# A change to a kernel

A Trainium2 kernel in Tile. Each change is traced through the code before it is run; then its result is given, and at the end why.

## The inputs

From the reference program:

~~~python
D_MODEL = 1024
BATCH = 1
SEQ = 2048
DEPTH = 1
ATT_HEADS = 16
ATT_KV_HEADS = 4
ATT_HEAD_DIM = 64
ATT_W = ATT_HEADS * ATT_HEAD_DIM
KV_W = ATT_KV_HEADS * ATT_HEAD_DIM
WINDOW = 128
BLOCK = 128
ROPE_THETA = 10000.0
SSD_HEADS = 8
SSD_HEAD_DIM = 64
SSD_W = SSD_HEADS * SSD_HEAD_DIM
SSD_GROUPS = 2
SSD_HPG = SSD_HEADS // SSD_GROUPS
SSD_STATE = 128
SSD_CONV = 5
CHUNK = 128
N_DIR = 2
XBC_W = SSD_W + 2 * SSD_GROUPS * SSD_STATE
MEM_LEN = 256
MEM_HEADS = 4
MEM_HEAD_DIM = 128
MEM_W = MEM_HEADS * MEM_HEAD_DIM
MIX_W = ATT_W + SSD_W + MEM_W
SPLIT_SIZES = (ATT_W, KV_W, KV_W, ATT_W, SSD_W, XBC_W, N_DIR * SSD_HEADS, MEM_W, MEM_W)
IN_W = ATT_W + 2 * KV_W + ATT_W + SSD_W + XBC_W + N_DIR * SSD_HEADS + 2 * MEM_W
EPS = 1e-6
kernel_name = "hymba_style_bidir_swa_ssd_memxattn_layer"
_drawn_inputs = setup_inputs
def setup_inputs(seed: int = 0) -> dict:
    key = jax.random.key(seed)
    ks = jax.random.split(key, 20)
    f32 = jnp.float32
    x = jax.random.normal(ks[0], (BATCH, SEQ, D_MODEL), f32)
    mem = jax.random.normal(ks[1], (BATCH, MEM_LEN, D_MODEL), f32)
    norm_mem_w = 1.0 + 0.02 * jax.random.normal(ks[2], (D_MODEL,), f32)
    norm_in_w = 1.0 + 0.02 * jax.random.normal(ks[3], (DEPTH, D_MODEL), f32)
    w_in = jax.random.normal(ks[4], (DEPTH, D_MODEL, IN_W), f32) * D_MODEL ** -0.5
    attn_sink = 0.5 * jax.random.normal(ks[5], (DEPTH, ATT_HEADS), f32)
    conv_w = jax.random.normal(ks[6], (DEPTH, SSD_CONV, XBC_W), f32) * SSD_CONV ** -0.5
    conv_b = 0.01 * jax.random.normal(ks[7], (DEPTH, XBC_W), f32)
    u = jax.random.uniform(ks[8], (DEPTH, N_DIR, SSD_HEADS), f32)
    dt0 = jnp.exp(u * (math.log(0.1) - math.log(0.001)) + math.log(0.001))
    dt_bias = dt0 + jnp.log(-jnp.expm1(-dt0))
    a_log = jnp.log(jax.random.uniform(ks[9], (DEPTH, N_DIR, SSD_HEADS), f32,
                                       minval=1.0, maxval=16.0))
    d_skip = 1.0 + 0.1 * jax.random.normal(ks[10], (DEPTH, SSD_HEADS), f32)
    ssd_norm_w = 1.0 + 0.02 * jax.random.normal(ks[11], (DEPTH, SSD_W), f32)
    w_mem_kv = jax.random.normal(ks[12], (DEPTH, D_MODEL, 2 * MEM_W), f32) * D_MODEL ** -0.5
    w_out = jax.random.normal(ks[13], (DEPTH, MIX_W, D_MODEL), f32) * MIX_W ** -0.5
    norm_out_w = 1.0 + 0.02 * jax.random.normal(ks[14], (D_MODEL,), f32)
    return {"x": x, "mem": mem, "norm_mem_w": norm_mem_w, "norm_in_w": norm_in_w,
            "w_in": w_in, "attn_sink": attn_sink, "conv_w": conv_w, "conv_b": conv_b,
            "dt_bias": dt_bias, "a_log": a_log, "d_skip": d_skip, "ssd_norm_w": ssd_norm_w,
            "w_mem_kv": w_mem_kv, "w_out": w_out, "norm_out_w": norm_out_w}
def setup_inputs(seed=0):
    import zlib
    import numpy as np
    out = dict(_drawn_inputs(seed))
    spreads = {}
    factors = {'norm_mem_w': 8.0,
     'norm_in_w': 4.575,
     'attn_sink': 8.0,
     'conv_b': 61.448,
     'd_skip': 28.024,
     'ssd_norm_w': 51.672,
     'norm_out_w': 8.258}
    for name, (base, spread) in spreads.items():
        noise = np.random.default_rng([zlib.crc32(name.encode()), seed]).standard_normal(out[name].shape)
        drawn = base * np.exp(spread * noise) if base else spread * noise
        out[name] = jnp.asarray(drawn.astype(out[name].dtype))
    for name, factor in factors.items():
        out[name] = (out[name] * factor).astype(out[name].dtype)
    return out
~~~

## The kernel

This version passes the check below. Parts that the changes do not touch are left out, as marked.

~~~python
from contextlib import ExitStack
import numpy as np
import concourse.bass as bass
import concourse.tile as tile
from concourse import mybir
from concourse.masks import make_identity
from concourse._compat import with_exitstack
F32 = mybir.dt.float32
F32R = mybir.dt.float32r
AF = mybir.ActivationFunctionType
ALU = mybir.AluOpType
PSUM = bass.MemoryType.PSUM
DRAM = bass.MemoryType.DRAM
P = 128
L = 2048
D = 1024
KT = D // P
NB = L // P
CH = 512
NPER = L // CH
NG = 4
NV = 272
MEM = 256
XW = CH + P
EPS = 1e-6
NEG = -1.0e30
WO1 = 9
WO_K = (0, 1, 2, 3, 12, 13, 14, 15, 8, 9, 10, 11, 4, 5, 6, 7)
T_K, T_XBC, T_Z, T_QM, T_GM = 16, 18, 26, 30, 34
def as32(ap):
    return ap.bitcast(F32)
def as32r(ap):
    return ap.bitcast(F32R)
@with_exitstack
def layer(ctx: ExitStack, tc: tile.TileContext, a: dict):
    nc = tc.nc
    def pool(name, bufs=1, space=None, stack=ctx, side="left"):
        kw = {} if space is None else {"space": space}
        return stack.enter_context(tc.tile_pool(name=name, bufs=bufs, side=side,
                                                reuse_waits="pool" if space == DRAM else "tile", **kw))
    const = pool("const")
    dram = pool("dram", space=DRAM)
# ... lines 43 to 46 left out
    sp = pool("sp")
    rx = ExitStack()
    st_ = pool("st_", stack=rx, side="right")
    wsp = pool("wsp", 3)
    wx = ExitStack()
    xhl = pool("xhl", 8, stack=wx)
    misc = pool("misc", 1, stack=wx)
    k_d = dram.tile([2, P, 2, L], F32, name="k_d")
    q_d = [dram.tile([2, P, 2, CH], F32, name=f"q_d{i}") for i in range(2)]
    xn_d = dram.tile([KT, P, L], F32, name="xn_d")
    xbc_d = dram.tile([8, P, L], F32, name="xbc_d")
    z_d = dram.tile([4, P, L], F32, name="z_d")
    y_d = dram.tile([4, P, L], F32, name="y_d")
    st_d = dram.tile([NB, 2, P, 512], F32, name="st_d")
    hb_d = dram.tile([NB, P, 512], F32, name="hb_d")
    f_d = dram.tile([NB * 16, P], F32, name="f_d")
    ef_d = dram.tile([NB * 16, P], F32, name="ef_d")
    mk_d = dram.tile([4, P, 2 * MEM], F32, name="mk_d")
    v_d = dram.tile([NB, P, 256], F32, name="v_d")
    mv_d = dram.tile([2, 2, P, 512], F32, name="mv_d")
    xr_d = dram.tile([NB, P, D], F32, name="xr_d")
    mix_d = dram.tile([16, P, L], F32, name="mix_d")
    turn = {"s": 0, "t": 0, "o": 0}
    until = {"s": [0.0] * 2, "t": [0.0] * 2, "o": [0.0]}
    def bank(pl, name):
        if name in turn:
            until[name][turn[name] % len(until[name])] = clock[0] + 3.0
            turn[name] += 1
        return pl.tile([P, 512], F32, name=name)
    def slot(name, n=1):
        while True:
            u = until[name]
            t = max(u[(turn[name] + i) % len(u)] for i in range(n))
            if t <= clock[0]:
                return
            yield max(t - clock[0], 0.1)
    def reads(name, us, back=1):
        u = until[name]
        u[(turn[name] - back) % len(u)] = clock[0] + us
    tc_order = ctx.enter_context(tc.manual_schedule(engines={mybir.EngineType.PE}))
    clock = [0.0]
    queues = {"att": [], "mem": [], "ssd": [], "inc": [], "fwd": []}
    limits = {"att": 3, "mem": 1, "ssd": 1, "inc": 1, "fwd": 1}
    active = {k: [] for k in queues}
    held = {"pm": 8, "pt": 3, "kst": 2}
    class Task:
        def __init__(self, gen):
            self.gen, self.ready, self.done = gen, 0.0, False
    def spawn(kind, gen):
        t = Task(gen)
        queues[kind].append(t)
        return t
    def advance(kind, t):
        try:
            t.ready = next(t.gen) + clock[0]
        except StopIteration:
            t.done = True
            active[kind].remove(t)
    def tick():
        for kind, q in queues.items():
            for t in list(active[kind]):
                if t.ready <= clock[0]:
                    advance(kind, t)
            while q and len(active[kind]) < limits[kind]:
                t = q.pop(0)
                active[kind].append(t)
                advance(kind, t)
    def idle(until):
        while clock[0] < until:
            tick()
            later = [t.ready for ts in active.values() for t in ts if t.ready > clock[0]]
            now = any(t.ready <= clock[0] for ts in active.values() for t in ts)
            if not now:
                clock[0] = min(later + [until])
    def need(*tasks):
        while not all(t.done for t in tasks):
            idle(clock[0] + 0.1)
    def main(gen):
        while True:
            try:
                next(gen)
            except StopIteration as e:
                return e.value
            tick()
    def take(what, n):
        while held[what] < n:
            yield 0.5
        held[what] -= n
    def mm(out, lhsT, rhs, start, stop):
        n = rhs.free_size()
        if rhs.dtype == F32R:
            clock[0] += 0.212 if n <= 160 else max(n, 256) * 0.000422
        else:
            clock[0] += max(n, 128) * 0.00167 * (0.5 if lhsT.free_size() <= 64 else 1.0)
        nc.tensor.matmul(out, lhsT=lhsT, rhs=rhs, start=start, stop=stop)
    def tr(out, in_):
        clock[0] += 0.11
        nc.tensor.transpose(out, in_, ident)
    def split3(out, pairs, start=True, stop=True):
        n = len(pairs)
        for i, (sh, sl, mh, ml) in enumerate(pairs):
            mm(out, sh, mh, start and i == 0, False)
            mm(out, sh, ml, False, False)
            mm(out, sl, mh, False, stop and i == n - 1)
            if i % 2:
                yield
    def split(hi, lo, x, eng=None):
        nc.scalar.copy(hi, x)
        (eng or nc.vector).tensor_tensor(lo, x, as32(hi), ALU.subtract)
    def load_w(src):
        n = src.shape[-1]
        with tc.high_priority(offset=400):
            ws = wsp.tile([P, D], F32, name="ws", bufs=2)
            nc.sync.dma_start(ws[:, :n], src)
            wh = wsp.tile([P, D], F32R, name="wh")
            wl = wsp.tile([P, D], F32R, name="wl")
            split(wh[:, :n], wl[:, :n], ws[:, :n])
        return wh, wl
    def proj(w, xs, o, n):
        ps = bank(ps_pj, "pj")
        yield from split3(ps[:, :n], [(w[0][:, k * P:(k + 1) * P], w[1][:, k * P:(k + 1) * P], xs[0][k][:, o:o + n],
                            xs[1][k][:, o:o + n]) for k in range(KT)])
        return ps[:, :n]
    def projs(parts, xs, n):
        pss = [bank(ps_pj, "pj") for _ in parts]
        for k in range(KT):
            for ps, (w, o) in zip(pss, parts):
                yield from split3(ps[:, :n], [(w[0][:, k * P:(k + 1) * P], w[1][:, k * P:(k + 1) * P],
                                               xs[0][k][:, o:o + n], xs[1][k][:, o:o + n])], k == 0, k == KT - 1)
            yield
        return [ps[:, :n] for ps in pss]
    def gate(ps, out):
        th = misc.tile([P, XW], F32, name="th", bufs=2)
        n = ps.shape[-1]
        nc.scalar.activation(th[:, :n], ps, AF.Tanh, scale=0.5)
        nc.vector.scalar_tensor_tensor(out, th[:, :n], 1.0, ps, ALU.add, ALU.mult)
    def rope(pa, pb, tab):
        n = tab.shape[-1]
        small = 2 * n <= XW
        def half(name):
            if small:
                return misc.tile([P, XW], F32, name="xp", bufs=4)[:, :2 * n].rearrange("p (j t) -> p j t", j=2)
            return misc.tile([P, 2, CH], F32, name=name)[:, :, :n]
# ... lines 190 to 193 left out
        hi = as32r(half("rt1"))
        split(hi, as32r(t), t)
        return hi, as32r(t)
    ident = const.tile([P, P], F32, name="ident")
    make_identity(nc, ident)
    ones = const.tile([P, P], F32, name="ones")
    nc.vector.memset(ones, 1.0)
    tri_le = const.tile([P, P], F32, name="tri_le")
    nc.gpsimd.affine_select(tri_le, ones, pattern=[[1, P]], compare_op=ALU.is_ge, fill=0.0,
                            base=0, channel_multiplier=-1)
    tri_ge = const.tile([P, P], F32, name="tri_ge")
    nc.gpsimd.affine_select(tri_ge, ones, pattern=[[-1, P]], compare_op=ALU.is_ge, fill=0.0,
                            base=0, channel_multiplier=1)
    band = const.tile([P, 3 * P], F32, name="band")
# ... lines 208 to 212 left out
    neghalf = const.tile([P, 8], F32, name="neghalf")
    nc.vector.memset(neghalf, -0.5)
    nw = const.tile([P, KT], F32, name="nw")
    nwm = const.tile([P, KT], F32, name="nwm")
    cw = const.tile([P, 8, 5], F32, name="cw")
    cb = const.tile([P, 8], F32, name="cb")
    dsk = const.tile([P, 4], F32, name="dsk")
    snw = const.tile([P, 4], F32, name="snw")
    sink = const.tile([P, 16], F32, name="sink")
    sink8 = const.tile([P, 16], F32, name="sink8")
    dtb = const.tile([P, 16], F32, name="dtb")
    aneg = const.tile([P, 16], F32, name="aneg")
    dcy = const.tile([P, NB, 2, 8], F32, name="dcy")
    head = const.tile([P, 8, 4], F32, name="head")
# ... lines 227 to 239 left out
    def rstd_cols(src, nblk):
        ss = misc.tile([P, 8], F32, name="ss", bufs=2)
        s2 = misc.tile([P, 2, 8], F32, name="s2")
        for b in range(nblk):
            for j in range(2):
                xn = misc.tile([P, XW], F32, name="cu", bufs=3)[:, :CH]
                nc.sync.dma_start(xn, src[b * P:(b + 1) * P, j * CH:(j + 1) * CH])
                nc.scalar.activation(xn, xn, AF.Square, accum_out=s2[:, j, b:b + 1])
        nc.vector.tensor_tensor(ss[:, :nblk], s2[:, 0, :nblk], s2[:, 1, :nblk], ALU.add)
        nc.vector.tensor_scalar(ss[:, :nblk], ss[:, :nblk], 1.0 / D, EPS, ALU.mult, ALU.add)
        nc.gpsimd.tensor_tensor(ss[:, :nblk], ss[:, :nblk], neghalf[:, :nblk], ALU.pow)
        return ss
    def diag(cols, n):
        dg = misc.tile([P, XW], F32, name="th", bufs=2)
        for b in range(n):
            nc.vector.tensor_scalar(dg[:, b * P:(b + 1) * P], ident, cols[:, b:b + 1], None, ALU.mult)
        return dg
    def rows_bc(dg, n, out):
        for b in range(0, n, 4):
            m = min(4, n - b) * P
            ps = bank(ps_s, "s")
            mm(ps[:, :m], ones, dg[:, b * P:b * P + m], True, True)
            nc.scalar.copy(out[:, b * P:b * P + m], ps[:, :m])
    def window(c):
        s = max(CH * c - P, 0)
        e = L if c == NPER - 1 else CH * (c + 1) - P
        return s, e
    def cols_x(c):
        s, _ = window(c)
        w = CH * (c + 1) - s
        return rstd_cols(a["x"][s:s + w, :], w // P)
    def diag_x(c, cols):
        return diag(cols, (CH * (c + 1) - window(c)[0]) // P)
    def rows_x(c, dg):
        w = CH * (c + 1) - window(c)[0]
        rb = misc.tile([P, XW], F32, name="cu", bufs=3)
        rows_bc(dg, w // P, rb)
        return rb
    def norm_x(c, rb):
        s, _ = window(c)
        w = CH * (c + 1) - s
        for kt in range(KT):
            x32 = misc.tile([P, XW], F32, name="xp", bufs=4)[:, :w]
            nc.sync.dma_start(x32, a["xT"][kt * P:(kt + 1) * P, s:s + w])
            nc.vector.scalar_tensor_tensor(x32, x32, nw[:, kt:kt + 1], rb[:, :w], ALU.mult, ALU.mult)
            nc.sync.dma_start(xn_d[kt, :, s:s + w], x32)
    def prep_x(c, rb=None, raw=None):
        s, _ = window(c)
        w = CH * (c + 1) - s
        hs, ls = [], []
        for kt in range(KT):
            x32 = misc.tile([P, XW], F32, name="xp", bufs=4)[:, :w]
            if raw is None:
                nc.sync.dma_start(x32, xn_d[kt, :, s:s + w])
            else:
                nc.vector.scalar_tensor_tensor(x32, raw[kt], nw[:, kt:kt + 1], rb[:, :w], ALU.mult, ALU.mult)
            xh = xhl.tile([P, XW], F32R, name="xh")
            xl = xhl.tile([P, XW], F32R, name="xl")
            split(xh[:, :w], xl[:, :w], x32)
            hs.append(xh)
            ls.append(xl)
        return hs, ls
    def tables(t0, n):
        tab = misc.tile([P, 3, CH], F32, name="tab")[:, :, :n]
        nc.sync.dma_start(tab, a["trig"][:, :, t0:t0 + n])
        return tab
    dts = {}
    def keys(c, xs):
        s, e = window(c)
        wa, wb = load_w(a["w_in"][T_K]), load_w(a["w_in"][T_K + 1])
        n = e - s if e - s <= CH else (e - s) // 2
        pas = yield from projs([(wa, o) for o in range(0, e - s, n)], xs, n)
        for o, pa in zip(range(0, e - s, n), pas):
            tab = tables(s + o, n)
            pb = yield from proj(wb, xs, o, n)
            for w, t in enumerate(rope(pa, pb, tab)):
                nc.sync.dma_start(k_d[w, :, :, s + o:s + o + n], as32(t))
    def values(c, xs):
        s, e = window(c)
        nb = (e - s) // P
        if "task" in dts:
            need(dts["task"])
        wv = [load_w(a["w_v"][:, j * NV:min(j + 3, KT) * NV]) for j in (0, 3, 6)]
        raw = misc.tile([P, 5, 16], F32, name="dtraw")[:, :nb]
        for b in range(nb):
            ps = bank(ps_pj, "pj")
            tl = slice(b * P, (b + 1) * P)
            yield from split3(ps[:, :NV], [(xs[0][k][:, tl], xs[1][k][:, tl], wv[k // 3][0][:, (k % 3) * NV:(k % 3 + 1) * NV],
                                 wv[k // 3][1][:, (k % 3) * NV:(k % 3 + 1) * NV]) for k in range(KT)])
            if b % 2 == 0:
                m = min(2, nb - b)
                v = misc.tile([P, XW], F32, name="cu", bufs=3)[:, :m * 256].rearrange("p (m d) -> p m d", m=m)
            nc.scalar.mul(v[:, b % 2], ps[:, :256], 0.5)
            if b % 2 == m - 1:
                nc.sync.dma_start(v_d[s // P + b - m + 1:s // P + b + 1].rearrange("b p d -> p b d"), v)
            nc.scalar.copy(raw[:, b, :], ps[:, 256:NV])
        dts["task"] = spawn("ssd", steps(s, nb, raw))
    def steps(s, nb, raw):
        yield 1.0
        dt, fc, win = (sp.tile([P, 5, 2, 8], F32, name=nm, bufs=3)[:, :nb] for nm in ("dt", "fc", "win"))
        for b in range(nb):
            dts[s // P + b] = (dt[:, b], fc[:, b], win[:, b])
        q = misc.tile([P, 5, 16], F32, name="dq")[:, :nb]
# ... lines 343 to 380 left out
        fr = misc.tile([P, 2, 2 * P], F32, name="gm")[:, :, :P]
# ... lines 382 to 386 left out
    def conv(c, xs, i):
        s, e = window(c)
        w = e - s
        wt = load_w(a["w_in"][T_XBC + i])
        raw = misc.tile([P, XW + 6], F32, name="raw", bufs=2)
        n = w if w <= CH else w // 2
        for o in range(0, w, n):
            ps = yield from proj(wt, xs, o, n)
            nc.scalar.copy(raw[:, 2 + o:2 + o + n], ps)
        if e == L:
            nc.vector.memset(raw[:, 2 + w:4 + w], 0.0)
        else:
            nc.vector.tensor_copy(raw[:, 2 + w:6 + w], head[:, i])
        o0, o1 = (s + 2 if s else 0), min(e + 2, L)
        if s:
            nc.vector.tensor_copy(head[:, i], raw[:, 2:6])
        else:
            nc.vector.memset(raw[:, 0:2], 0.0)
        cnt, r0 = o1 - o0, o0 - s
        u = misc.tile([P, XW], F32, name="cu", bufs=3)[:, :cnt]
        th = misc.tile([P, XW], F32, name="th", bufs=2)[:, :cnt]
        nc.scalar.activation(u, raw[:, r0:r0 + cnt], AF.Identity, bias=cb[:, i:i + 1], scale=cw[:, i, 0:1])
        for k in range(1, 5):
            nc.vector.scalar_tensor_tensor(u, raw[:, r0 + k:r0 + k + cnt], cw[:, i, k:k + 1], u, ALU.mult, ALU.add)
        nc.scalar.activation(th, u, AF.Tanh)
        nc.vector.scalar_tensor_tensor(u, th, 1.0, u, ALU.add, ALU.mult)
        nc.sync.dma_start(xbc_d[i, :, o0:o1], u)
    def z_gate(c, xs, i):
        w = load_w(a["w_in"][T_Z + i])
        zt = misc.tile([P, CH], F32, name="gm")
        ps = yield from proj(w, xs, CH * c - window(c)[0], CH)
        gate(ps, zt)
        nc.sync.dma_start(z_d[i, :, CH * c:CH * (c + 1)], zt)
    def heads(c, xs, g, tab):
        qo = CH * c - window(c)[0]
        wa, wb = load_w(a["w_in"][4 * g]), load_w(a["w_in"][4 * g + 1])
        pa = yield from proj(wa, xs, qo, CH)
        pb = yield from proj(wb, xs, qo, CH)
        qs = ap_.tile([P, 4, CH], F32R, name="qs", bufs=2)
        for w, t in enumerate(rope(pa, pb, tab)):
            nc.sync.dma_start(q_d[g % 2][w], as32(t))
            nc.sync.dma_start(as32(qs)[w * 64:(w + 1) * 64], q_d[g % 2][w].rearrange("(r p) j t -> (p j) r t", r=4))
        gt = ap_.tile([P, 2, CH], F32, name="gt", bufs=2)
        for u in range(2):
            ps = yield from proj(load_w(a["w_in"][4 * g + 2 + u]), xs, qo, CH)
            gate(ps, gt[:, u])
        kv = {}
        return [spawn("att", attention(c, g, i, qs, gt, kv)) for i in range(4 * c, 4 * c + 4)]
    def attention(c, g, i, qs, gt, kv):
        lo, hi = max(4 * c - 1, 0), min(4 * c + 4, NB - 1)
# ... lines 437 to 442 left out
        if i == 4 * c:
            yield from take("kst", 1)
            kst = [ap_.tile([P, 6 * P], F32R, name=nm, bufs=2) for nm in ("khh", "kll")]
# ... lines 446 to 449 left out
            vg = ap_.tile([P, 6, 64], F32, name="vg", bufs=2)
# ... lines 451 to 457 left out
        pm = ap_.tile([P, 4, 3 * P + 4], F32, name="pm", bufs=2)
        mx = ap_.tile([P, 4], F32, name="mx", bufs=3)
        den = ap_.tile([P, 4], F32, name="den", bufs=3)
# ... lines 461 to 483 left out
        pts = [ap_.tile([P, 512], F32, name="pt", bufs=3) for _ in range(nk)]
# ... lines 485 to 504 left out
        ao = ap_.tile([P, 2, P], F32, name="ao", bufs=2)
# ... lines 506 to 508 left out
    def carry(st, c, d):
        s = sp.tile([P, 512], F32, name="carry")
        nc.sync.dma_start(s, st_d[c, d])
        new = sp.tile([P, 512], F32, name="state", bufs=2)
        dec = dcy[:, c, d, :].unsqueeze(2).broadcast_to([P, 8, 64])
        nc.gpsimd.tensor_tensor(new.rearrange("p (r e) -> p r e", r=8), st.rearrange("p (r e) -> p r e", r=8),
                                dec, ALU.mult)
        nc.gpsimd.tensor_tensor(new, new, s, ALU.add)
        return new
    def ssd_load(c, g):
        dt, fc, win = dts[c]
        xc = sp.tile([P, 4, P], F32, name="xc", bufs=2)
        nc.sync.dma_start(xc, xbc_d[4 * g:4 * g + 4, :, c * P:(c + 1) * P].rearrange("j p t -> p j t"))
        fb = sp.tile([P, 2, 4, P], F32, name="fb", bufs=1)
        nc.sync.dma_start(fb, f_d[c * 16:(c + 1) * 16].rearrange("(d h) t -> d h t", d=2)[:, 4 * g:4 * g + 4, :]
                          .partition_broadcast(P))
        ee = sp.tile([P, 4, P], F32, name="b0")
        for r in range(4):
            hd = slice(4 * g + r, 4 * g + r + 1)
            nc.scalar.activation(ee[:, r], fb[:, 0, r], AF.Identity, bias=fc[:, 0, hd])
            nc.vector.scalar_tensor_tensor(ee[:, r], fb[:, 1, r], fc[:, 1, hd], ee[:, r], ALU.add, ALU.min)
        nc.scalar.activation(ee, ee, AF.Exp)
        return xc, ee
    def ssd_local(blocks):
        parts = [(c, g) for c in blocks for g in range(2)]
        nxt = ssd_load(*parts[0])
        yield 12.0
        for i, (c, g) in enumerate(parts):
            dt, fc, win = dts[c]
            if c == NB - 1 and g == 0:
                state["b"] = sp.tile([P, 512], F32, name="state", bufs=2)
                nc.vector.memset(state["b"], 0.0)
            xc, ee = nxt
            yield from slot("t")
            tt = bank(ps_t, "t")
            for j in range(3):
                tr(tt[:, j * P:(j + 1) * P], xc[:, j])
            reads("t", 1.3)
            nat = sp.tile([P, 3 * P], F32, name="nat", bufs=1)
            nc.scalar.copy(nat, tt[:, :3 * P])
            yield from slot("s")
            pc = bank(ps_s, "s")
            mm(pc[:, :P], xc[:, 2], xc[:, 3], True, True)
            reads("s", 1.5)
            cbm = sp.tile([P, 2, P], F32, name="cbm")
            nc.vector.tensor_tensor(cbm[:, 0], pc[:, :P], tri_le, ALU.mult)
            nc.vector.tensor_tensor(cbm[:, 1], pc[:, :P], tri_ge, ALU.mult)
            gg = sp.tile([P, 4, P], F32, name="b1")
            for r in range(4):
                hd = slice(4 * g + r, 4 * g + r + 1)
                nc.vector.tensor_scalar(gg[:, r], cbm[:, 0], dt[:, 0, hd], None, ALU.mult)
                nc.vector.scalar_tensor_tensor(gg[:, r], cbm[:, 1], dt[:, 1, hd], gg[:, r], ALU.mult, ALU.add)
            nc.gpsimd.tensor_tensor(gg, gg, ee, ALU.mult)
            xd = sp.tile([P, 2, 4, 64], F32, name="b2")
            for d in range(2):
                nc.gpsimd.tensor_tensor(xd[:, d], nat[:, 0:256].rearrange("p (r e) -> p r e", r=4),
                                        win[:, d, 4 * g:4 * g + 4].unsqueeze(2).broadcast_to([P, 4, 64]), ALU.mult)
            if i + 1 < len(parts):
                nxt = ssd_load(*parts[i + 1])
            yield 14.0
            yield from slot("o")
            py = bank(ps_o, "o")
            for pr in range(2):
                for u in range(2):
                    r = 2 * pr + u
                    mm(py[u * 64:(u + 1) * 64, pr * P:(pr + 1) * P], nat[:, r * 64:(r + 1) * 64], gg[:, r], True, True)
            reads("o", 1.6)
            yo = sp.tile([P, 2, P], F32, name="yo")
            for pr in range(2):
                nc.vector.scalar_tensor_tensor(yo[:, pr], xc[:, pr], dsk[:, 2 * g + pr:2 * g + pr + 1],
                                               py[:, pr * P:(pr + 1) * P], ALU.mult, ALU.add)
            nc.sync.dma_start(y_d[2 * g:2 * g + 2, :, c * P:(c + 1) * P].rearrange("j p t -> p j t"), yo)
            yield from slot("s")
            pst = bank(ps_s, "s")
            mm(pst, nat[:, 256:384], xd.rearrange("p d r e -> p (d r e)"), True, True)
            reads("s", 1.4)
            so = sp.tile([P, 2, 256], F32, name="carry")
            nc.scalar.copy(so, pst.rearrange("p (d c) -> p d c", d=2))
            nc.sync.dma_start(st_d[c, :, :, g * 256:(g + 1) * 256].rearrange("d p c -> p d c"), so)
            if g:
                nc.sync.dma_start(hb_d[c], state["b"])
                if c:
                    state["b"] = carry(state["b"], c, 1)
    def mem_project(c, xs, hd):
        qo = CH * c - window(c)[0]
        wq = load_w(a["w_in"][T_QM + hd])
        wg = load_w(a["w_in"][T_GM + hd])
        pq, pg = yield from projs([(wq, qo), (wg, qo)], xs, CH)
        qh = misc.tile([P, CH], F32R, name="qh")
        ql = misc.tile([P, CH], F32R, name="ql")
        nc.scalar.copy(qh, pq)
        nc.vector.tensor_tensor(ql, pq, as32(qh), ALU.subtract)
        gm = misc.tile([P, CH], F32, name="gmm")
        gate(pg, gm)
        mkt = misc.tile([P, 2 * MEM], F32R, name="mkt")
        nc.sync.dma_start(as32(mkt), mk_d[hd])
        mvt = misc.tile([P, 2, 2, P], F32R, name="mvt")
        nc.sync.dma_start(as32(mvt), mv_d[:, :, :, hd * P:(hd + 1) * P].rearrange("u m p d -> p u m d"))
        return spawn("mem", mem_attention(c, hd, qh, ql, gm, mkt, mvt))
    def mem_attention(c, hd, qh, ql, gm, mkt, mvt):
        yield 11.0
        pms = []
        for half in range(2):
# ... lines 612 to 618 left out
            mx = misc.tile([P, 2], F32, name="mmx", bufs=3)
            nc.vector.tensor_reduce(mx, ss.rearrange("p (j m) -> p j m", j=2), mybir.AxisListType.X, ALU.max)
            nc.vector.tensor_scalar(mx, mx, -(128.0 ** -0.5), None, ALU.mult)
            pm = misc.tile([P, 2, MEM], F32, name="mpm", bufs=2)
            den = misc.tile([P, 2], F32, name="mden", bufs=3)
# ... lines 624 to 634 left out
        for m in range(2):
# ... lines 636 to 639 left out
            hi = ap_.tile([P, 512], F32R, name="pt", bufs=3)
            nc.scalar.copy(hi, tt)
            pts.append((tt, hi))
        for m, (tt, hi) in enumerate(pts):
            lo = misc.tile([P, 512], F32R, name="mpm", bufs=2)
            nc.vector.tensor_tensor(lo, tt, as32(hi), ALU.subtract)
            pts[m] = tt, hi, lo
        yield 3.0
        yield from slot("o")
        oo = bank(ps_o, "o")
        for _ in split3(oo, [(mvt[:, 0, m], mvt[:, 1, m], pts[m][1], pts[m][2]) for m in range(2)]):
# ... lines 651 to 653 left out
        nc.vector.tensor_tensor(gm, oo, gm, ALU.mult)
        nc.sync.dma_start(mix_d[12 + hd, :, c * CH:(c + 1) * CH], gm)
    def incoming(c):
        if c == 0:
            state["f"] = sp.tile([P, 512], F32, name="state", bufs=2)
            nc.vector.memset(state["f"], 0.0)
        tl = slice(c * P, (c + 1) * P)
        cc = sp.tile([P, 2, P], F32, name="cbm")
        nc.sync.dma_start(cc, xbc_d.rearrange("(g j) p t -> p g j t", g=2)[:, :, 3, tl])
        hbt = sp.tile([P, 512], F32, name="b2")
        nc.sync.dma_start(hbt, hb_d[c])
        ef = sp.tile([P, 2, 4, P], F32, name="fb", bufs=1)
# ... lines 666 to 668 left out
        yield 7.0
        for d, st_ in enumerate((state["f"], hbt)):
            yield from slot("s")
            py = bank(ps_s, "s")
# ... lines 673 to 676 left out
            if d == 0:
                yield 0.6
        nc.gpsimd.tensor_tensor(ef[:, 0], ef[:, 0], ef[:, 1], ALU.add)
        if c < NB - 1:
            state["f"] = carry(state["f"], c, 0)
        inc[c] = ef
    inc = {}
    def forward(c):
        if c == 0:
            while not ssd_t.done:
                yield 1.0
            spawn("inc", incoming(0))
        tl = slice(c * P, (c + 1) * P)
        yy = sp.tile([P, 4, P], F32, name="b0")
        nc.sync.dma_start(yy, y_d[:, :, tl].rearrange("j p t -> p j t"))
        zz = sp.tile([P, 4, P], F32, name="b1")
        nc.sync.dma_start(zz, z_d[:, :, tl].rearrange("j p t -> p j t"))
        while c not in inc:
            yield 1.0
        nc.gpsimd.tensor_tensor(yy, yy, inc[c][:, 0], ALU.add)
        spawn("inc", incoming(c + 1)) if c < NB - 1 else None
        nc.gpsimd.tensor_tensor(yy, yy, zz, ALU.mult)
        nc.scalar.activation(zz, yy, AF.Square)
        zv = zz.rearrange("p (g j) t -> p g j t", g=2)
        nc.vector.tensor_tensor(zv[:, :, 0], zv[:, :, 0], zv[:, :, 1], ALU.add)
        yield 11.0
        yield from slot("t")
        pn = bank(ps_t, "t")
        for g in range(2):
            mm(pn[:, g:g + 1], zv[:, g, 0], ones[:, 0:1], True, True)
        reads("t", 1.0)
        rn = sp.tile([P, 2], F32, name="rn", bufs=2)
        nc.vector.tensor_scalar(rn, pn[:, :2], 1.0 / 256.0, 4.0 * EPS, ALU.mult, ALU.add)
        nc.gpsimd.tensor_tensor(rn, rn, neghalf[:, :2], ALU.pow)
        dg = sp.tile([P, 2, P], F32, name="yo")
        for g in range(2):
            nc.vector.tensor_scalar(dg[:, g], ident, rn[:, g:g + 1], None, ALU.mult)
        yield 5.5
        yield from slot("t")
        pn = bank(ps_t, "t")
        mm(pn[:, :2 * P], ones, dg.rearrange("p g t -> p (g t)"), True, True)
        reads("t", 2.0)
        for j in range(4):
            nc.vector.scalar_tensor_tensor(yy[:, j], yy[:, j], snw[:, j:j + 1], pn[:, (j // 2) * P:(j // 2 + 1) * P],
                                           ALU.mult, ALU.mult)
        nc.sync.dma_start(mix_d[8:12, :, tl].rearrange("j p t -> p j t"), yy)
    nc.sync.dma_start(nwm, a["nw_mem"])
    memh = st_.tile([P, KT, MEM], F32R, name="memh")
    meml = st_.tile([P, KT, MEM], F32R, name="meml")
    ms = [st_.tile([P, 4, MEM], F32, name="ms", bufs=2) for _ in range(2)]
# ... lines 727 to 733 left out
    xraw = [st_.tile([P, XW], F32, name="xraw", bufs=KT) for _ in range(KT)]
    with tc.high_priority(offset=0):
        for k in range(KT):
            nc.sync.dma_start(xraw[k], a["xT"][k * P:(k + 1) * P, x0:])
    msq = st_.tile([P, 4, MEM], F32, name="msq")
# ... lines 739 to 744 left out
    mh, ml = ([t[:, k] for k in range(KT)] for t in (memh, meml))
    mrow = misc.tile([P, MEM], F32, name="gm")
    vcol = const.tile([P, 2], F32, name="vcol")
    def rstd_sq(sq, nblk):
        pn = bank(ps_t, "t")
        for b in range(nblk):
            mm(pn[:, b:b + 1], sq[:, b * P:(b + 1) * P], ones[:, 0:1], True, True)
        ss = misc.tile([P, 8], F32, name="ss", bufs=2)
        with tc.high_priority(offset=300):
            nc.vector.tensor_scalar(ss[:, :nblk], pn[:, :nblk], 1.0 / D, EPS, ALU.mult, ALU.add)
            nc.gpsimd.tensor_tensor(ss[:, :nblk], ss[:, :nblk], neghalf[:, :nblk], ALU.pow)
        return ss
    def mem_keys(hd, w):
        ps = bank(ps_pj, "pj")
        yield from split3(ps[:, :MEM], [(w[0][:, k * P:(k + 1) * P], w[1][:, k * P:(k + 1) * P], mh[k], ml[k])
                                        for k in range(KT)])
        return ps[:, :MEM]
    def mem_keys_out(hd, ps):
        mk = st_.tile([P, 2 * MEM], F32R, name="mk", bufs=2)
        kf = st_.tile([P, MEM], F32, name="kf")
        nc.vector.tensor_tensor(kf, ps, mrow, ALU.mult)
        split(mk[:, :MEM], mk[:, MEM:], kf)
        nc.sync.dma_start(mk_d[hd], as32(mk))
# ... lines 768 to 772 left out
    xsq = misc.tile([P, XW + 6], F32, name="raw", bufs=2)[:, :XW]
    for k in range(KT):
        sq = xsq if k == 0 else misc.tile([P, XW], F32, name="th", bufs=2)
# ... lines 776 to 779 left out
    def mem_values(k2, w=None):
        wh, wl = w or load_w(a["w_mv"][k2])
        for m in range(2):
            yield from split3(pss[m], [(mh[2 * k2 + j][:, m * P:(m + 1) * P], ml[2 * k2 + j][:, m * P:(m + 1) * P],
                                        wh[:, j * 512:(j + 1) * 512], wl[:, j * 512:(j + 1) * 512])
                                       for j in range(2)], start=k2 == 0, stop=k2 == 3)
# ... lines 786 to 795 left out
    rb = st_.tile([P, XW], F32, name="rb")
    with tc.high_priority(offset=200):
# ... lines 798 to 803 left out
    for m in range(2):
        mv = msq[:, 2 * m:2 * m + 2].rearrange("p j t -> p (j t)")
        mvs = [st_.tile([P, 512], F32R, name="mk", bufs=2) for _ in range(2)]
# ... lines 807 to 813 left out
    ap_ = pool("ap_", stack=rx, side="right")
    att = {}
    mem_t = None
    fwd = []
    for c in range(NPER - 1, -1, -1):
        if c < NPER - 1:
# ... lines 820 to 822 left out
        for g in range(NG):
            if c and g == 1:
                cols = cols_x(c - 1)
            if c and g == 2:
                dg = diag_x(c - 1, cols)
            if g >= 2:
                need(*att[c, g - 2])
            elif c < NPER - 1:
                need(*att[c + 1, g + 2])
            if c == 0:
                need(mem_t)
                mem_t = main(mem_project(c, xs, g))
            att[c, g] = main(heads(c, xs, g, tab))
            if c and g == 2:
                norm_x(c - 1, rows_x(c - 1, dg))
            for i in range(2 * g, 2 * g + 2) if c else ((0, 1, 2, 3, 4), (5, 6, 7), (), ())[g]:
                main(conv(c, xs, i))
                if i == 7:
                    ssd_t = spawn("ssd", ssd_local(range(4 * c + 3, 4 * c - 1, -1)))
            for i in (g,) if c else ((), (0,), (1,), (2, 3))[g]:
                main(z_gate(c, xs, i))
            if c:
                if mem_t is not None:
                    need(mem_t)
                mem_t = main(mem_project(c, xs, g))
        if c == 0:
            fwd = [spawn("fwd", forward(b)) for b in range(NB)]
        if c:
            with tc.high_priority(offset=200):
                xs = prep_x(c - 1)
    need(mem_t)
    woh, wol = {}, {}
    for k in WO_K[:3]:
        woh[k], wol[k] = load_w(a["w_out"][k * P:(k + 1) * P, :])
    wx.close()
    fp = pool("fp")
    wo = pool("wo")
    def load_wo(pl, k):
        ws = wsp.tile([P, D], F32, name="ws", bufs=2) if k % 2 else fp.tile([P, D], F32, name="xr", bufs=2)
        nc.sync.dma_start(ws, a["w_out"][k * P:(k + 1) * P, :])
        wol[k] = pl.tile([P, D], F32R, name=f"wol{k}")
        woh[k] = pl.tile([P, D], F32R, name=f"woh{k}")
        split(woh[k], wol[k], ws, nc.vector)
    for k in WO_K[3:WO1]:
        load_wo(wo, k)
    nwo = fp.tile([P, D], F32, name="nwo")
    nc.sync.dma_start(nwo, a["nw_out"].partition_broadcast(P))
    def rest_wo():
        rx.close()
        wo2 = pool("wo2", side="right")
        for k in WO_K[WO1:]:
            load_wo(wo2, k)
    def mixed(c, qs):
        mh, ml = {}, {}
        for q in qs:
            lo = fp.tile([P, 4, P], F32R, name="mxl", bufs=6)
            nc.sync.dma_start(as32(lo), mix_d[4 * q:4 * q + 4, :, c * P:(c + 1) * P].rearrange("j p t -> p j t"))
            hi = fp.tile([P, 4, P], F32R, name="mxh", bufs=5)
            split(hi, lo, as32(lo))
            for j in range(4):
                mh[4 * q + j], ml[4 * q + j] = hi[:, j], lo[:, j]
        return mh, ml
    def products(pf, mh, ml, order, first, last):
        for j, (n_, k) in enumerate(order):
            cs = slice(n_ * 512, (n_ + 1) * 512)
            yield from split3(pf[n_], [(mh[k], ml[k], woh[k][:, cs], wol[k][:, cs])], k == first, k == last)
            if j % 2:
                yield
            if k == last:
                yield n_
    def early(c):
        pf = [bank(ps_pj, "pj") for _ in range(2)]
        mh, ml = mixed(c, (0, 3))
        xr = fp.tile([P, D], F32, name="xr", bufs=2)
        nc.sync.dma_start(xr, a["x"][c * P:(c + 1) * P, :])
        order = [(n_, k) for k in mh for n_ in range(2)]
        if begun:
            order.sort(key=lambda v: v[0])
        for n_ in products(pf, mh, ml, order, WO_K[0], WO_K[7]):
            if n_ is not None:
                cs = slice(n_ * 512, (n_ + 1) * 512)
                nc.vector.tensor_tensor(xr[:, cs], pf[n_], xr[:, cs], ALU.add)
            yield
        nc.sync.dma_start(xr_d[c], xr)
        begun.add(c)
    begun = set()
    def out_block(c):
        tl = slice(c * P, (c + 1) * P)
        pf = [bank(ps_pj, "pj") for _ in range(2)]
        for qs in (((2, 1),) if c in begun else ((0, 3), (2, 1))):
# ... lines 913 to 915 left out
            if qs[0] == 0 or c in begun:
                xr = fp.tile([P, D], F32, name="xr", bufs=2)
# ... lines 918 to 926 left out
        sq = fp.tile([P, 512], mybir.dt.bfloat16, name="sq")
        s2 = fp.tile([P, 2], F32, name="s2", bufs=2)
        rs = fp.tile([P, 1], F32, name="rs", bufs=2)
# ... lines 930 to 935 left out
        for n_ in range(2):
            cs = slice(n_ * 512, (n_ + 1) * 512)
            nc.vector.scalar_tensor_tensor(xr[:, cs], xr[:, cs], rs, nwo[:, cs], ALU.mult, ALU.mult)
            nc.sync.dma_start(a["out"][tl, cs], xr[:, cs])
    last = NB - 1
    while not all(t.done for ts in att.values() for t in ts):
        if last < 4:
            need(*[t for ts in att.values() for t in ts])
        else:
            main(early(last))
            last -= 1
    rest_wo()
    while last > 3 and not fwd[1].done:
        main(early(last))
        last -= 1
    for c in range(NB):
        main(out_block(c))
def _columns():
    r32, r64, r128 = np.arange(32), np.arange(64), np.arange(128)
    tiles = []
    for g in range(4):
        for o in (0, 32):
# ... lines 958 to 968 left out
def prepare(x, mem, norm_mem_w, norm_in_w, w_in, attn_sink, conv_w, conv_b, dt_bias, a_log, d_skip, ssd_norm_w,
            w_mem_kv, w_out, norm_out_w):
    f = lambda v: np.ascontiguousarray(np.asarray(v))
    x0, mem0, wi, wm, wo = (np.asarray(v)[0] for v in (x, mem, w_in, w_mem_kv, w_out))
    tiles = _columns()
    ktp = lambda w: w.reshape(-1, P, w.shape[-1]).transpose(1, 0, 2)
    rows = np.concatenate([4 * g * 64 + np.concatenate([(j * 64) + np.arange(64), (j + 2) * 64 + np.arange(64)])
                           for g in range(4) for j in range(2)] + [np.arange(1024, 2048)])
# ... lines 977 to 981 left out
    tbl = lambda fn: f(np.tile(fn(ang.astype(np.float64)).astype(np.float32).T, (4, 1)))
# ... lines 983 to 1001 left out
def kernel(**inputs):
# ... lines 1003 to 1007 left out
    for name, arr in arrays.items():
        feed[f"in_{name}_dram"] = arr
        args[name] = nc.dram_tensor(f"in_{name}_dram", arr.shape, mybir.dt.from_np(arr.dtype), kind="ExternalInput").ap()
    args["out"] = nc.dram_tensor("out_0_dram", (L, D), F32, kind="ExternalOutput").ap()
# ... lines 1012 to 1016 left out
~~~

## The check

Each version is built for the chip and then run in the instruction-level simulator with its race detector on. The run must end, and the outputs must be finite and agree with the reference within bounds. A version can fail by a data race, a semaphore race, a deadlock, NaN or inf, wrong values, a read of memory that it has not written, or a refusal by the build. The simulator fills memory that was never written with NaN and refuses most reads of bytes that still belong to an earlier tile. Tile gives a tile its slot at its first write; tiles of one tag take their slots in the order in which the code first writes them, while other ready work may be reordered; a deadlock over slots is found when the kernel is built.

## Change 1, to the kernel above

~~~diff
--- before.py
+++ after.py
@@ -85,8 +85,8 @@
         u[(turn[name] - back) % len(u)] = clock[0] + us
     tc_order = ctx.enter_context(tc.manual_schedule(engines={mybir.EngineType.PE}))
     clock = [0.0]
-    queues = {"att": [], "mem": [], "ssd": [], "inc": [], "fwd": []}
-    limits = {"att": 3, "mem": 1, "ssd": 1, "inc": 1, "fwd": 1}
+    queues = {"att": [], "mem": [], "ssd": [], "inc": [], "fwd": [], "io": []}
+    limits = {"att": 3, "mem": 1, "ssd": 1, "inc": 1, "fwd": 1, "io": 1}
     active = {k: [] for k in queues}
     held = {"pm": 8, "pt": 3, "kst": 2}
     class Task:
@@ -142,6 +142,7 @@
     def tr(out, in_):
         clock[0] += 0.11
         nc.tensor.transpose(out, in_, ident)
+    pin = tc.keep_in_program_order
     def split3(out, pairs, start=True, stop=True):
         n = len(pairs)
         for i, (sh, sl, mh, ml) in enumerate(pairs):
@@ -237,18 +238,30 @@
         nc.sync.dma_start(snw, a["ssd_norm"])
         nc.sync.dma_start(sink, a["sink"].partition_broadcast(P))
         nc.vector.tensor_scalar(sink8, sink, 8.0, None, ALU.mult)
-    def rstd_cols(src, nblk):
+    def cols_x(c, out):
+        s, _ = window(c)
+        nblk = (CH * (c + 1) - s) // P
         ss = misc.tile([P, 8], F32, name="ss", bufs=2)
         s2 = misc.tile([P, 2, 8], F32, name="s2")
-        for b in range(nblk):
-            for j in range(2):
-                xn = misc.tile([P, XW], F32, name="cu", bufs=3)[:, :CH]
-                nc.sync.dma_start(xn, src[b * P:(b + 1) * P, j * CH:(j + 1) * CH])
-                nc.scalar.activation(xn, xn, AF.Square, accum_out=s2[:, j, b:b + 1])
+        jobs = [(b, j) for b in range(nblk) for j in range(2)]
+        tiles = []
+        def load():
+            if len(tiles) < len(jobs):
+                b, j = jobs[len(tiles)]
+                xn = misc.tile([P, XW], F32, name="xp", bufs=4)[:, :CH]
+                nc.sync.dma_start(xn, a["x"][s + b * P:s + (b + 1) * P, j * CH:(j + 1) * CH])
+                tiles.append(xn)
+        for _ in range(3):
+            load()
+        yield 8.0
+        for i, (b, j) in enumerate(jobs):
+            pin(nc.scalar.activation(tiles[i], tiles[i], AF.Square, accum_out=s2[:, j, b:b + 1]))
+            load()
+            yield 3.0
         nc.vector.tensor_tensor(ss[:, :nblk], s2[:, 0, :nblk], s2[:, 1, :nblk], ALU.add)
         nc.vector.tensor_scalar(ss[:, :nblk], ss[:, :nblk], 1.0 / D, EPS, ALU.mult, ALU.add)
         nc.gpsimd.tensor_tensor(ss[:, :nblk], ss[:, :nblk], neghalf[:, :nblk], ALU.pow)
-        return ss
+        out["cols"] = ss
     def diag(cols, n):
         dg = misc.tile([P, XW], F32, name="th", bufs=2)
         for b in range(n):
@@ -264,10 +277,6 @@
         s = max(CH * c - P, 0)
         e = L if c == NPER - 1 else CH * (c + 1) - P
         return s, e
-    def cols_x(c):
-        s, _ = window(c)
-        w = CH * (c + 1) - s
-        return rstd_cols(a["x"][s:s + w, :], w // P)
     def diag_x(c, cols):
         return diag(cols, (CH * (c + 1) - window(c)[0]) // P)
     def rows_x(c, dg):
@@ -275,14 +284,28 @@
         rb = misc.tile([P, XW], F32, name="cu", bufs=3)
         rows_bc(dg, w // P, rb)
         return rb
-    def norm_x(c, rb):
+    def norm_x(c, out):
         s, _ = window(c)
         w = CH * (c + 1) - s
+        tiles = []
+        def load():
+            if len(tiles) < KT:
+                x32 = misc.tile([P, XW], F32, name="xp", bufs=4)[:, :w]
+                nc.sync.dma_start(x32, a["xT"][len(tiles) * P:(len(tiles) + 1) * P, s:s + w])
+                tiles.append(x32)
+        for _ in range(4):
+            load()
+        yield 8.0
+        while "rows" not in out:
+            yield 1.0
         for kt in range(KT):
-            x32 = misc.tile([P, XW], F32, name="xp", bufs=4)[:, :w]
-            nc.sync.dma_start(x32, a["xT"][kt * P:(kt + 1) * P, s:s + w])
-            nc.vector.scalar_tensor_tensor(x32, x32, nw[:, kt:kt + 1], rb[:, :w], ALU.mult, ALU.mult)
-            nc.sync.dma_start(xn_d[kt, :, s:s + w], x32)
+            if kt == 4:
+                yield 6.0
+            pin(nc.vector.scalar_tensor_tensor(tiles[kt], tiles[kt], nw[:, kt:kt + 1], out["rows"][:, :w],
+                                               ALU.mult, ALU.mult))
+            nc.sync.dma_start(xn_d[kt, :, s:s + w], tiles[kt])
+            load()
+            yield 2.0
     def prep_x(c, rb=None, raw=None):
         s, _ = window(c)
         w = CH * (c + 1) - s
@@ -522,13 +545,19 @@
         fb = sp.tile([P, 2, 4, P], F32, name="fb", bufs=1)
         nc.sync.dma_start(fb, f_d[c * 16:(c + 1) * 16].rearrange("(d h) t -> d h t", d=2)[:, 4 * g:4 * g + 4, :]
                           .partition_broadcast(P))
+        return xc, fb
+    def ssd_decay(c, g, fb):
+        dt, fc, win = dts[c]
         ee = sp.tile([P, 4, P], F32, name="b0")
         for r in range(4):
             hd = slice(4 * g + r, 4 * g + r + 1)
-            nc.scalar.activation(ee[:, r], fb[:, 0, r], AF.Identity, bias=fc[:, 0, hd])
-            nc.vector.scalar_tensor_tensor(ee[:, r], fb[:, 1, r], fc[:, 1, hd], ee[:, r], ALU.add, ALU.min)
+            i1 = nc.scalar.activation(ee[:, r], fb[:, 0, r], AF.Identity, bias=fc[:, 0, hd])
+            i2 = nc.vector.scalar_tensor_tensor(ee[:, r], fb[:, 1, r], fc[:, 1, hd], ee[:, r], ALU.add, ALU.min)
+            if r == 0:
+                pin(i1)
+                pin(i2)
         nc.scalar.activation(ee, ee, AF.Exp)
-        return xc, ee
+        return ee
     def ssd_local(blocks):
         parts = [(c, g) for c in blocks for g in range(2)]
         nxt = ssd_load(*parts[0])
@@ -538,7 +567,8 @@
             if c == NB - 1 and g == 0:
                 state["b"] = sp.tile([P, 512], F32, name="state", bufs=2)
                 nc.vector.memset(state["b"], 0.0)
-            xc, ee = nxt
+            xc, fb = nxt
+            ee = ssd_decay(c, g, fb)
             yield from slot("t")
             tt = bank(ps_t, "t")
             for j in range(3):
@@ -644,7 +674,7 @@
             lo = misc.tile([P, 512], F32R, name="mpm", bufs=2)
             nc.vector.tensor_tensor(lo, tt, as32(hi), ALU.subtract)
             pts[m] = tt, hi, lo
-        yield 3.0
+        yield 4.5
         yield from slot("o")
         oo = bank(ps_o, "o")
         for _ in split3(oo, [(mvt[:, 0, m], mvt[:, 1, m], pts[m][1], pts[m][2]) for m in range(2)]):
@@ -666,7 +696,7 @@
         ev = ef_d[c * 16:(c + 1) * 16].rearrange("(d q u) t -> u d q t", d=2, u=2)
         for u in range(2):
             nc.sync.dma_start(ef[u * 64:(u + 1) * 64], ev[u].partition_broadcast(64))
-        yield 7.0
+        yield 8.5
         for d, st_ in enumerate((state["f"], hbt)):
             yield from slot("s")
             py = bank(ps_s, "s")
@@ -699,7 +729,7 @@
         nc.scalar.activation(zz, yy, AF.Square)
         zv = zz.rearrange("p (g j) t -> p g j t", g=2)
         nc.vector.tensor_tensor(zv[:, :, 0], zv[:, :, 0], zv[:, :, 1], ALU.add)
-        yield 11.0
+        yield 13.0
         yield from slot("t")
         pn = bank(ps_t, "t")
         for g in range(2):
@@ -821,10 +851,13 @@
             main(values(c, xs))
         tab = tables(CH * c, CH)
         for g in range(NG):
-            if c and g == 1:
-                cols = cols_x(c - 1)
+            if c and g == 0:
+                ahead = {}
+                cols_t = spawn("io", cols_x(c - 1, ahead))
             if c and g == 2:
-                dg = diag_x(c - 1, cols)
+                need(cols_t)
+                dg = diag_x(c - 1, ahead["cols"])
+                norm_t = spawn("io", norm_x(c - 1, ahead))
             if g >= 2:
                 need(*att[c, g - 2])
             elif c < NPER - 1:
@@ -834,7 +867,7 @@
                 mem_t = main(mem_project(c, xs, g))
             att[c, g] = main(heads(c, xs, g, tab))
             if c and g == 2:
-                norm_x(c - 1, rows_x(c - 1, dg))
+                ahead["rows"] = rows_x(c - 1, dg)
             for i in range(2 * g, 2 * g + 2) if c else ((0, 1, 2, 3, 4), (5, 6, 7), (), ())[g]:
                 main(conv(c, xs, i))
                 if i == 7:
@@ -848,17 +881,30 @@
         if c == 0:
             fwd = [spawn("fwd", forward(b)) for b in range(NB)]
         if c:
+            need(norm_t)
             with tc.high_priority(offset=200):
                 xs = prep_x(c - 1)
     need(mem_t)
     woh, wol = {}, {}
     for k in WO_K[:3]:
         woh[k], wol[k] = load_w(a["w_out"][k * P:(k + 1) * P, :])
+    def mixed_tiles(c, qs, los, his):
+        mh, ml = {}, {}
+        for q, lo, hi in zip(qs, los, his):
+            nc.sync.dma_start(as32(lo), mix_d[4 * q:4 * q + 4, :, c * P:(c + 1) * P].rearrange("j p t -> p j t"))
+            split(hi, lo, as32(lo))
+            for j in range(4):
+                mh[4 * q + j], ml[4 * q + j] = hi[:, j], lo[:, j]
+        return mh, ml
+    first = [wsp.tile([P, D], F32R, name="ws", bufs=2).rearrange("p (u j t) -> p u j t", u=2, j=4) for _ in range(2)]
+    first = mixed_tiles(NB - 1, (0, 3), *([t[:, 0], t[:, 1]] for t in first))
     wx.close()
     fp = pool("fp")
     wo = pool("wo")
+    idle(clock[0] + 3.0)
     def load_wo(pl, k):
-        ws = wsp.tile([P, D], F32, name="ws", bufs=2) if k % 2 else fp.tile([P, D], F32, name="xr", bufs=2)
+        ws = (wsp.tile([P, D], F32, name="ws", bufs=2) if k % 2 and pl is not wo else
+              fp.tile([P, D], F32, name="nwo") if k == 13 else fp.tile([P, D], F32, name="xr", bufs=2))
         nc.sync.dma_start(ws, a["w_out"][k * P:(k + 1) * P, :])
         wol[k] = pl.tile([P, D], F32R, name=f"wol{k}")
         woh[k] = pl.tile([P, D], F32R, name=f"woh{k}")
@@ -873,15 +919,8 @@
         for k in WO_K[WO1:]:
             load_wo(wo2, k)
     def mixed(c, qs):
-        mh, ml = {}, {}
-        for q in qs:
-            lo = fp.tile([P, 4, P], F32R, name="mxl", bufs=6)
-            nc.sync.dma_start(as32(lo), mix_d[4 * q:4 * q + 4, :, c * P:(c + 1) * P].rearrange("j p t -> p j t"))
-            hi = fp.tile([P, 4, P], F32R, name="mxh", bufs=5)
-            split(hi, lo, as32(lo))
-            for j in range(4):
-                mh[4 * q + j], ml[4 * q + j] = hi[:, j], lo[:, j]
-        return mh, ml
+        los, his = ([fp.tile([P, 4, P], F32R, name=nm, bufs=n) for _ in qs] for nm, n in (("mxl", 6), ("mxh", 5)))
+        return mixed_tiles(c, qs, los, his)
     def products(pf, mh, ml, order, first, last):
         for j, (n_, k) in enumerate(order):
             cs = slice(n_ * 512, (n_ + 1) * 512)
@@ -892,7 +931,7 @@
                 yield n_
     def early(c):
         pf = [bank(ps_pj, "pj") for _ in range(2)]
-        mh, ml = mixed(c, (0, 3))
+        mh, ml = mixed(c, (0, 3)) if begun else first
         xr = fp.tile([P, D], F32, name="xr", bufs=2)
         nc.sync.dma_start(xr, a["x"][c * P:(c + 1) * P, :])
         order = [(n_, k) for k in mh for n_ in range(2)]
@@ -945,7 +984,7 @@
             main(early(last))
             last -= 1
     rest_wo()
-    while last > 3 and not fwd[1].done:
+    while last > 3 and not fwd[2].done:
         main(early(last))
         last -= 1
     for c in range(NB):
~~~

### Trace

1. The diff, hunk by hunk.
 - The queue "io" is added with limit 1.
 - `pin = tc.keep_in_program_order` is added.
 - `cols_x` becomes a generator; its x tiles move from tag "cu" (3) to "xp" (4), and it uses "ss" and "s2".
 - `norm_x` becomes a generator that prefetches four "xp" tiles and reads `out["rows"]`, a "cu" tile.
 - `ssd_load` now returns `xc, fb`; the new `ssd_decay` makes `ee` (tag "b0") from `fb` (tag "fb", one slot), with pins.
 - Yields grow: 3.0 to 4.5, 7.0 to 8.5, 11.0 to 13.0.
 - The main loop spawns the two io tasks and adds `need(cols_t)` and `need(norm_t)`.
 - The tail has `mixed_tiles`, `first` in two "ws" slots, an `idle`, other staging tags in `load_wo`, `mixed` rewritten, `early` using `first`, and `fwd[2]` in place of `fwd[1]`.

2. `cols_x` sizes. For the argument c-1 = 2, s = 896 and nblk = (1536-896)/128 = 5, giving 10 jobs. For c-1 = 0, s = 0 and nblk = 4, giving 8 jobs. `s2[:, j, b:b+1]` stays inside [P,2,8], and every column that is summed is written by its own Square. The slice `a["x"][s + b*P : ...]` selects the same rows as the old `src`.

3. Slots of "xp" in `cols_x`. Tiles 0, 1, 2 are loaded first. Trip 0 squares tile 0 and loads tile 3 into the fourth slot. Trip 1 squares tile 1 and loads tile 4, which needs one slot; tile 0's last access is already traced. At trip 6 tile 9 is loaded and tiles 7 and 8 are still unread, so three are live. Later calls to `load()` stop at `len(jobs)`. No tile waits on a release that is traced after it.

4. Does another "xp" user fall between an io load and its use? `rope` uses "xp" only when 2n <= 640. In `keys(3)`, e-s = 640 and n = 320, so it does, but that runs before the g loop spawns anything. For c = 2 and c = 1, n = 512; for c = 0, n = 384 and 768 > 640; `heads` uses n = 512. None of these touch "xp". `prep_x(c-1)` does use it, but `need(norm_t)` stands before it. In the printed lines the tag belongs to one user at a time. The left-out lines of `attention` and `mem_attention` cannot be checked for it.

5. `norm_x` takes all four slots at g == 2. `need(cols_t)` comes first, so the ten squares are traced. It then polls `while "rows" not in out`. Main sets `ahead["rows"]` after `heads(c, xs, 2, tab)`. Can main block before that? It blocks in `need(*att[c, 0])`, and "att" is its own queue, independent of "io". So the flag is set. `ahead` is the same dict that the task received, and it is fresh per c.

6. Trips of `norm_x`. kt = 0 multiplies tile 0, stores it, and loads tile 4 into the slot that frees when that store lands; that store is traced before the load. kt = 4 multiplies tile 4. kt = 7 uses tile 7, and `load()` stops at KT. Width w is 640, or 512 for chunk 0, and the row tile has 640 columns. `xn_d[kt, :, s:s+w]` is written wholly before `need(norm_t)` returns, so the reads in `prep_x` are traced after their writers and Tile orders them. The old code had the same bytes under the same name.

7. The row tile now lives longer in "cu" (3 slots). After it come `conv` 4 and 5 with one "cu" each, then z_gate, mem_project, heads(3), and convs 6 and 7. Could a conv starve for a slot held by rows? Two slots remain, each conv's `u` ends with its own store, and no conv needs two. By the clock model the last multiply comes at about 6 + 7*2 = 20 after rows, while conv 6 is 5 + 5 + 5 + 10 + 20 later. Even if slots were handed out in rotation, rows would be released in program order before the third `u`. This closes for a cycle.

8. `dg` (tag "th", 2 slots) is written before heads(2) and read by `rows_x` after it, with two `gate` tiles in between. Their readers are VectorE instructions of the same gate, so one remaining slot serves both. Even if the second gate waited for `dg`, the `rows_bc` matmul does not read the gate's output.

9. What do the pins add? The pinned Square and multiplies depend only on DMAs and tiles traced earlier. An order that follows the trace cannot make them wait on later work, given steps 3, 6 and 7. The exact meaning of `keep_in_program_order` is a builder matter and the Trainium skill does not say.

10. `ssd_local` and the single "fb" slot. Part i does `xc, fb = nxt`, and `ssd_decay` reads fb; only afterwards does `nxt = ssd_load(*parts[i+1])` write a new fb. For i = 0 the fb comes from before `yield 12.0`. For the last i nothing is prefetched. `incoming` also uses "fb", but `forward(0)` waits for `ssd_t.done`. "b0": the next `ee` is written after `gg`'s multiply with the old one. `xc` has two slots, and the current one is still read by `yo` while the next is loading. `fc` is reached through `dts[c]`, whose steps task stands ahead in the same limit-1 queue. All close.

11. The ALU form in `ssd_decay` is unchanged: ScalarE reads fb and writes ee[:, r], then VectorE adds and takes the minimum in place. Tile supplies the semaphore for each.

12. Longer yields change where the instructions sit in the traced order, the TensorE order included. In `mem_attention`, `oo` is taken after `slot("o")`, and data dependencies are still Tile's. `need(mem_t)` still precedes `wx.close()`, and no io task exists at c = 0. The misc tiles of `steps` must also be finished by then; by the clock, `ssd_local` of chunk 1 takes about 130 and c = 0's main work about 175, and neither changed materially. Parts of `steps` are left out.

13. `first`: [P,1024] F32R with u = 2, j = 4 gives t = 128. The generator yields los = halves of tile 0 and his = halves of tile 1. `mixed_tiles` loads lo as F32, copies to hi, then rewrites lo as lo - hi in place, as before. `mix_d` rows 0..3 and 12..15 of block 15 belong to chunk 3; `need(*att[c + 1, g + 2])` and the waits on `mem_t` at chunk 2 show that their writers are traced already. No unwritten DRAM is read.

14. Do the two "ws" slots get stuck? `load_wo(wo, ...)` for k = 3, 12, 13, 14, 15, 8 uses no "ws": k = 13 uses "nwo" and the others "xr". `rest_wo` takes "ws" for 9, 11, 5, 7. If `early(15)` ran before it, `first` is released. If attention had already ended, `early(15)` is traced after `rest_wo`; its matmuls then need wh/woh of `WO_K[:8]`, which are already loaded, and no "ws" tile, so they can run and free the slots. `begun` empties the choice only for the first call, which has c = NB-1 = 15, matching `first`.

15. "nwo" has one slot: k = 13's staging is read by its split, then `nwo` is written; the second tile waits for the first, whose readers are earlier in the trace. Tile sizes equal those of the tag, so space does not grow.

16. `mixed` makes two lo and two hi handles before writing; writes still go lo, hi, lo, hi with 6 and 5 slots. The name `first` in `products` is its own parameter. `fwd[2]` exists (16 tasks) and `last > 3` bounds the loop. The waits inside `out_block` are in left-out lines.

17. Weighing. No printed line gives an unordered access, a starved slot or an unwritten read. The riskiest new access is the prefetch of four "xp" tiles held until `ahead["rows"]`; it is closed by `need(cols_t)` before it and `need(norm_t)` before `prep_x`. Next comes `first` occupying both "ws" slots, closed by `pl is not wo`. The remaining doubt is a slot cycle through pins or unseen lines. The forecast is that the version passes.

Verdict before the run: it passes the check (chance of passing: 83 in 100).

### Result

The version passed the check.

## Why change 1 passed

A near version deadlocked:

~~~text
DeadlockException: Deadlock detected!
Tile ws_14103 (needed by I-14104, InstDMACopy from kernel.py::907) is waiting for a slot of tag 'ws' (without tag= or offset=, a tile's tag is its name) of pool 'wsp' (bufs=2); all of that tag's slots are held by ws_14041, ws_14042.
Tile mxl_14787 (needed by I-14791, InstDMACopy from kernel.py::894) is waiting for a slot of tag 'mxl' (without tag= or offset=, a tile's tag is its name) of pool 'fp' (bufs=6); all of that tag's slots are held by mxl_14300, mxl_14301, mxl_14513, mxl_14514, mxl_14637, mxl_14638.
[cut]
~~~

From that version to this one:

~~~diff
--- before.py
+++ after.py
@@ -904,5 +904,6 @@
     idle(clock[0] + 3.0)
     def load_wo(pl, k):
-        ws = wsp.tile([P, D], F32, name="ws", bufs=2) if k % 2 and k > 3 else fp.tile([P, D], F32, name="xr", bufs=2)
+        ws = (wsp.tile([P, D], F32, name="ws", bufs=2) if k % 2 and pl is not wo else
+              fp.tile([P, D], F32, name="nwo") if k == 13 else fp.tile([P, D], F32, name="xr", bufs=2))
         nc.sync.dma_start(ws, a["w_out"][k * P:(k + 1) * P, :])
         wol[k] = pl.tile([P, D], F32R, name=f"wol{k}")
@@ -984,5 +985,5 @@
             last -= 1
     rest_wo()
-    while last > 3 and not fwd[1].done:
+    while last > 3 and not fwd[2].done:
         main(early(last))
         last -= 1
~~~

The tightest place is the pair of "ws" slots. `first` fills both, and its hi and lo halves are read by the matmuls of `early(15)`. Those matmuls also need `woh[k]` and `wol[k]` for k = 0 to 3 and 12 to 15. `load_wo(wo, k)` still has to stage k = 3, 12, 13, 14, 15 and 8.

The near version chose "ws" by `k % 2 and k > 3`, so k = 13 and 15 asked for it. The message has `ws_14103` waiting while `ws_14041` and `ws_14042` hold both slots. Line 907 is the DMA in `load_wo`, and k = 13 is the first load there that asks for "ws", so this is the staging of k = 13 behind the two tiles of `first`. The slots free only after matmuls that need the weight being staged, which is a cycle. The wait on `mxl_14787` is likely a consequence, since the held "mxl" tiles wait for matmuls further down the stalled TensorE order.

Here `k % 2 and pl is not wo` keeps every load into `wo` off "ws". k = 13 stages in the single "nwo" slot, the other five in "xr". "ws" returns only in `rest_wo`, for 9, 11, 5 and 7, none of which `early` multiplies. The rule, that a tile waits for a slot of its tag, comes from the message; the cycle comes from the code.

On a chip. No chip run of this version is shown, and a pass in the simulator leaves that open.

The trace in hindsight. No step's conclusion is false, but step 13 cites the wrong wait for part of it. `need(*att[c + 1, g + 2])` covers groups 2 and 3 of chunk 3, while `rows` in `prepare` gives `mix_d` rows 0 to 3 to groups 0 and 1, whose tasks `need(*att[c, g - 2])` waits for at c = 3. Step 14 decided it: the six loads into `wo` avoid "ws", and the `early(15)` matmuls need only `WO_K[:8]`, so the slots of `first` can free. Step 15 closes the "nwo" detour. Step 14 did not spell out the cycle that a "ws" staging of 13 would make, and step 17 ranked the "xp" prefetch above it. Recounted: 10 and 8 jobs in step 2, three live "xp" tiles in step 3, about 20 on the clock in step 7. The pass settles for this build the doubts about the pins, the longer yields and slot cycles. Steps 4, 12 and 16 touched left-out lines; step 12 also rested on clock estimates.

To carry over. When a change parks data in the slots of a staging tag, list every later tile of that tag and check that none stages an operand needed by the instructions that free the parked data.
